# A change to a kernel

A Trainium2 kernel in raw Bass. Each change is traced through the code before it is run; then its result is given, and at the end why.

## The inputs

From the reference program:

~~~python
D_MODEL = 1024
BATCH = 1
SEQ = 512
DEPTH = 1
CHUNK = 64
Q_BLOCK = 128
GLA_HEADS = 4
GLA_DK = 128
GLA_DV = 256
GLA_RANK = 16
GLA_TAU = 16.0
GLA_QK = GLA_HEADS * GLA_DK
GLA_V = GLA_HEADS * GLA_DV
FOX_HEADS = 8
FOX_HD = 128
FOX_W = FOX_HEADS * FOX_HD
N_EXPERTS = 32
TOP_K = 4
D_FF = 1024
SWIGLU_LIMIT = 7.0
SWIGLU_ALPHA = 1.702
MOE_BLOCK = 128
LN_EPS = 1e-5
DEEPNORM_ALPHA = (2 * DEPTH) ** 0.25
DEEPNORM_BETA = (8 * DEPTH) ** -0.25
IN_SPLITS = (GLA_QK, GLA_QK, GLA_V, GLA_RANK, GLA_V, FOX_W, FOX_W, FOX_W, FOX_HEADS, D_MODEL, D_MODEL)
IN_COLS = sum(IN_SPLITS)
kernel_name = "gla_fox_gated_hybrid_moe_deepnorm"
_drawn_inputs = setup_inputs
def setup_inputs(seed: int = 0) -> dict:
    key = jax.random.key(seed)
    ks = jax.random.split(key, 24)
    L, D, E = DEPTH, D_MODEL, N_EXPERTS
    nrm = lambda k, shape: jax.random.normal(k, shape, jnp.float32)
    col_scale = np.ones((IN_COLS,), np.float32)
    off = 2 * GLA_QK
    col_scale[off:off + GLA_V] = DEEPNORM_BETA
    off = 2 * GLA_QK + GLA_V + GLA_RANK + GLA_V + 2 * FOX_W
    col_scale[off:off + FOX_W] = DEEPNORM_BETA
    w_in = nrm(ks[1], (L, D, IN_COLS)) * (D ** -0.5) * jnp.asarray(col_scale)
    return {
        "x": nrm(ks[0], (BATCH, SEQ, D)),
        "ln_in_g": 1.0 + 0.02 * nrm(ks[2], (D,)),
        "ln_in_b": 0.02 * nrm(ks[3], (D,)),
        "w_in": w_in,
        "w_gla_gate_up": nrm(ks[4], (L, GLA_RANK, GLA_QK)) * (GLA_RANK ** -0.5),
        "b_gla_gate": 1.0 + 0.5 * nrm(ks[5], (L, GLA_QK)),
        "g_gla_norm": 1.0 + 0.02 * nrm(ks[6], (L, GLA_DV)),
        "b_forget": 4.0 + 0.5 * nrm(ks[7], (L, FOX_HEADS)),
        "w_gla_proj": nrm(ks[8], (L, GLA_V, D)) * (GLA_V ** -0.5) * DEEPNORM_BETA,
        "w_fox_proj": nrm(ks[9], (L, FOX_W, D)) * (FOX_W ** -0.5) * DEEPNORM_BETA,
        "w_out": nrm(ks[10], (L, D, D)) * (D ** -0.5) * DEEPNORM_BETA,
        "ln_mix_g": 1.0 + 0.02 * nrm(ks[11], (L, D)),
        "ln_mix_b": 0.02 * nrm(ks[12], (L, D)),
        "w_router": nrm(ks[13], (L, D, E)) * (D ** -0.5),
        "b_router": 0.01 * nrm(ks[14], (L, E)),
        "w_gate_up": nrm(ks[15], (L, E, D, 2 * D_FF)) * (D ** -0.5) * DEEPNORM_BETA,
        "b_gate_up": 0.02 * nrm(ks[16], (L, E, 2 * D_FF)),
        "w_down": nrm(ks[17], (L, E, D_FF, D)) * (D_FF ** -0.5) * DEEPNORM_BETA,
        "b_down": 0.02 * nrm(ks[18], (L, E, D)),
        "ln_ffn_g": 1.0 + 0.02 * nrm(ks[19], (L, D)),
        "ln_ffn_b": 0.02 * nrm(ks[20], (L, D)),
    }
def setup_inputs(seed=0):
    import zlib
    import numpy as np
    out = dict(_drawn_inputs(seed))
    spreads = {}
    factors = {'w_gla_gate_up': 4.491,
     'g_gla_norm': 29.232,
     'b_forget': 57.112,
     'b_router': 6.92,
     'b_gate_up': 8.0,
     'b_down': 6.319,
     'ln_ffn_g': 8.042,
     'ln_ffn_b': 8.362,
     'w_fox_proj': 3.687}
    for name, (base, spread) in spreads.items():
        noise = np.random.default_rng([zlib.crc32(name.encode()), seed]).standard_normal(out[name].shape)
        drawn = base * np.exp(spread * noise) if base else spread * noise
        out[name] = __import__('jax').numpy.asarray(drawn.astype(out[name].dtype))
    for name, factor in factors.items():
        out[name] = (out[name] * factor).astype(out[name].dtype)
    return out
~~~

## The kernel

This version passes the check below. Parts that the changes do not touch are left out, as marked.

~~~python
import numpy as np
import concourse.bass as bass
from concourse import mybir
ALU = mybir.AluOpType
ACT = mybir.ActivationFunctionType
F32 = mybir.dt.float32
F32R = mybir.dt.float32r
BF16 = mybir.dt.bfloat16
I32 = mybir.dt.int32
U32 = mybir.dt.uint32
AX_X = mybir.AxisListType.X
P = 128
D = 1024
T = 512
TT = T // P
KT = D // P
# ... lines 17 to 22 left out
E = 32
# ... lines 24 to 29 left out
OVMAX = 16
# ... lines 31 to 42 left out
RAW, SPL = 4, 3
XRAW, XSPL = 6, 4
HK = KT // 2
# ... lines 46 to 57 left out
NCD = len(DENSE)
# ... lines 59 to 67 left out
GUC, DNC = KT, 4
STEPC = GUC + DNC
# ... lines 70 to 78 left out
        self.engine, self.sem, self.start, self.used = engine, sem, start, 0
# ... lines 80 to 88 left out
def build(nc, a, out):
    base = -(-nc.sbuf_base // 128) * 128
    def at(name, kb, shape, dtype=F32):
        return nc.alloc_sbuf_tensor_at(name, shape, dtype, offset=base + int(kb * 1024))
# ... lines 93 to 134 left out
    h2 = at("h2", 80, [P, TT, D])
    lnmix_g = at("lnmix_g", 160, [P, D])
    lnmix_b = at("lnmix_b", 164, [P, D])
    h2T = at("h2T", 128, [P, KT, T])
# ... lines 139 to 144 left out
    ovflag = at("ovflag", 106, [3 * E, 1])
# ... lines 146 to 164 left out
    bd = at("bd", 108, [P, D])
    row_t = at("row_t", 108, [P, D])
# ... lines 167 to 173 stand in the diff
    wlo2 = at("wlo2", 112, [P, CE], F32R)
    slots = at("slots", 124, [P, TT, P], F32R)
    slots1 = at("slots1", 126, [P, TT, P], F32R)
    xT1_hi = at("xT1_hi", 176, [P, KT, P], F32R)
    xT1_lo = at("xT1_lo", 120, [P, KT, P], F32R)
    pre = at("pre", 144, [P, 2, CE])
    xg = at("xg", 144, [P, D])
    xT_hi = at("xT_hi", 148, [P, KT, P], F32R)
    xT_lo = at("xT_lo", 152, [P, KT, P], F32R)
    gate_t = at("gate_t", 156, [P, FF])
    up_t = at("up_t", 160, [P, FF])
    act_t = at("act_t", 164, [P, FF])
    aT_hi = at("aT_hi", 168, [P, KT, P], F32R)
# ... lines 187 to 192 stand in the diff
    incl = at("incl", 193, [P, P])
    strict = at("strict", 193.5, [P, P])
# ... lines 195 to 198 left out
    w_rt = at("w_rt", 197.5, [P, KT, E])
    sm_raw = at("sm_raw", 198.5, [P, KT, RANK + FH])
    sm_hi = at("sm_hi", 199.25, [P, KT, RANK + FH], F32R)
    sm_lo = at("sm_lo", 200, [P, KT, RANK + FH], F32R)
# ... lines 203 to 233 left out
    queue = vec(4, 2)
# ... lines 235 to 241 left out
    psA = nc.alloc_psum_tensor("psA", [P, 4, 512], F32)
    psX = nc.alloc_psum_tensor("psX", [P, 4, 512], F32)
    psD, psT = psX[:, 0:2, :], psX[:, 2:4, :]
    h_dram = nc.dram_tensor("h_dram", [T, D], F32, kind="Internal").ap()
    h2_dram = nc.dram_tensor("h2_dram", [T, D], F32, kind="Internal").ap()
    list_dram = nc.dram_tensor("list_dram", [P * LE, 2], F32, kind="Internal").ap()
    acc_dram = nc.dram_tensor("acc_dram", [T, D], F32, kind="Internal").ap()
    bgu_dram = nc.dram_tensor("bgu_dram", [2, E * 2 * FF], F32R, kind="Internal").ap()
    bgu_rows = bgu_dram.rearrange("s (e c) -> s e c", e=E)
    S = nc.alloc_semaphore
# ... lines 252 to 259 left out
    bias_out = S("bias_out")
    h_norm, h_turned, hT_hi_s, hT_lo_s, h_out, h_back = (
# ... lines 262 to 270 stand in the diff
    ds_done, st_ready, go_done, otok_ready, go_turned, gla_out = (
        S("ds_done"), S("st_ready"), S("go_done"), S("otok_ready"), S("go_turned"), S("gla_out"))
# ... lines 273 to 281 left out
    pre_in = [S(f"pre_in{n}") for n in range(2)]
# ... lines 283 to 292 stand in the diff
    bd_in, gt_done, gT_ready = S("bd_in"), S("gt_done"), S("gT_ready")
# ... lines 294 to 299 left out
    gu_done, up_ev = S("gu_done"), S("up_ev")
    gate_min, silu_done, act_ready = S("gate_min"), S("silu_done"), S("act_ready")
    aturn_done, aT_hi_s, aT_lo_s = S("aturn_done"), S("aT_hi_s"), S("aT_lo_s")
# ... lines 303 to 308 stand in the diff
    none_left, match_seq = S("none_left"), S("match_seq")
# ... lines 310 to 318 left out
    def bcast(vector, n=D):
# ... lines 320 to 338 left out
    def tile_no(i, c):
        return STEPC * (i - 1) + GUC + c
    def down_used(i):
# ... lines 342 to 347 stand in the diff
        ss = c % XSPL
        return (whi[:, ss, :], wlo[:, ss, :]) if ss < SPL else (whi2[:], wlo2[:])
# ... lines 350 to 357 left out
    def logits_at(t):
        return psA[:, 2, 0:E] if t == TT - 1 else psX[:, 1, t * E:(t + 1) * E]
# ... lines 360 to 362 left out
    def _(sp):
        def load_x(t):
            sp.dma_start(xt[:, t, :], x_tiles[t]).then_inc(x_in[t], 16)
        def load_params():
# ... lines 367 to 378 left out
            sp.dma_start(bias_raw[:], a["b_gate_up"][0].rearrange("e (q c) -> (e q) c", c=512)).then_inc(bias_in, 16)
# ... lines 380 to 439 left out
        sp.wait_ge(y_out, 16 * (E - 2))
        finish(0)
        sp.wait_ge(routed, 1)
# ... lines 443 to 456 left out
    def _(pool):
# ... lines 458 to 541 left out
        def gather(tables, turned):
# ... lines 543 to 548 left out
            pool.sem_inc(gathers, 1)
            g.indirect_dma_start(xg[:], None, h2_dram, bass.IndirectOffsetOnAxis(ap=gidx[:, 0:1], axis=0),
                                 bounds_check=token_bound, oob_is_err=False).then_inc(xg_in, 16)
        def scatter(i):
            pool.wait_ge(y_ready, i + 1)
            if isinstance(i, int) and i == 0:
                pool.wait_ge(acc_out, 16 * TT)
            else:
                pool.wait_ge(y_out, 16 * i)
            pool.sem_inc(scatters, 1)
            g.indirect_dma_start(acc_dram, bass.IndirectOffsetOnAxis(ap=didx[:, 0:1], axis=0), y_t[:], None,
                                 bounds_check=token_bound, oob_is_err=False, compute_op=ALU.add).then_inc(y_out, 16)
# ... lines 561 to 566 stand in the diff
            g.dma_start(bd[32 * r:32 * (r + 1), :], a["b_down"][0]).then_inc(bd_in, 16)
        for t in range(TT):
# ... lines 569 to 572 left out
        pool.wait_ge(gu_done, 1)
        load_bgu(1)
        gather(3, 2)
        list_tile(2)
        list_tile(3)
# ... lines 578 to 584 stand in the diff
            pool.wait_ge(ridx_ready, 1)
            pool.wait_ge(stage_ready, TT + t + 1)
            pool.wait_ge(y_out, 16 * (i - 1))
            g.indirect_dma_start(acc_dram, bass.IndirectOffsetOnAxis(ap=ridx[:, t:t + 1], axis=0), h2[:, t, :], None,
                                 bounds_check=token_bound, oob_is_err=False, compute_op=ALU.add).then_inc(bias_added, 16)
# ... lines 590 to 598 stand in the diff
            scatter(i - 1)
        for i in range(1, 3 + TT):
            body(i, False)
        with pool.Fori(3 + TT, E - 2) as i:
            body(i, False)
        body(E - 2, False)
        pool.wait_ge(y_out, 16 * (E - 2))
# ... lines 606 to 620 left out
        with pool.If(count > 0):
# ... lines 622 to 624 left out
            pool.wait_ge(y_out, 16 * (E - 1))
            pool.sem_inc(scatters, 1)
            g.indirect_dma_start(acc_dram, bass.IndirectOffsetOnAxis(ap=ridx[:, 1:2], axis=0), y_t[:], None,
                                 bounds_check=token_bound, oob_is_err=False).then_inc(y_out, 16)
            with pool.Fori(0, count) as j:
                e = pool.value_load(ovtab[0:1, bass.ds(j, 1)], min_val=0, max_val=E - 1)
                gather(E + 4 + j, E + j)
                load_bgu(e)
# ... lines 633 to 637 left out
        pool.sem_inc(scatters, 1)
# ... lines 639 to 641 left out
    def _(act):
        s_ = nc.scalar
# ... lines 644 to 646 left out
        def dense_hi(c):
# ... lines 648 to 650 left out
            s_.copy(whi[:, c % SPL, :], raw[:, c % RAW, :]).then_inc(hi_ready, 1)
# ... lines 652 to 660 left out
        def x_root(t):
# ... lines 662 to 664 left out
            s_.activation(rstd[:, t:t + 1], asq[:, t:t + 1], ACT.Sqrt, bias=eps_c, scale=1.0 / D).then_inc(std_ready, 1)
        def h_hi(t):
            act.wait_ge(h_turned, t + 2)
            ps = psX[:, 2 * (t % 2):2 * (t % 2) + 2, :].rearrange("p b (k c) -> p (b k) c", k=4)
            s_.copy(hT_hi[:, :, t * P:(t + 1) * P], ps).then_inc(hT_hi_s, 1)
# ... lines 670 to 673 left out
        def row_stats(n, row, chain):
# ... lines 675 to 678 left out
            s_.activation(lstd[:, n:n + 1], lsum[:, 2 * n + 1:2 * n + 2], ACT.Sqrt, bias=eps_f,
                          scale=1.0 / D).then_inc(std_ready, 1)
        def final_stats(t, loaded, chain):
# ... lines 682 to 686 left out
            s_.activation(rstd[:, t:t + 1], asq[:, t:t + 1], ACT.Sqrt, bias=eps_f, scale=1.0 / D).then_inc(std_ready, 1)
# ... lines 688 to 694 left out
        s_.copy(lnin_g[:], psA[:, 0:2, :].rearrange("p b c -> p (b c)")).then_inc(lnin_ready, 1)
        h_hi_half(1)
        dense_hi(1)
        s_.copy(lnin_b[:], psA[:, 2:4, :].rearrange("p b c -> p (b c)")).then_inc(lnin_ready, 1)
# ... lines 699 to 707 left out
        s_.copy(sm_hi[:], sm_raw[:]).then_inc(small_hi, 1)
        act.wait_ge(bias_in, 16)
        s_.copy(bias_hi[:], bias_raw[:]).then_inc(small_hi, 1)
        def evacuate(c, half):
# ... lines 712 to 716 left out
            if kind in BY_TOKEN:
                if kind == "gv" and half == 0:
                    act.wait_ge(h_out, 16 * TT)
                for t in (2 * half, 2 * half + 1):
                    src = psA[:, t, :]
                    pair = j // 2
                    if kind == "fv":
                        ins = s_.copy(fv[:, 4 * pair:4 * pair + 4, t, :], src.rearrange("p (h c) -> p h c", h=4))
                    else:
                        ins = s_.copy({"gk": gk, "gv": gv}[kind][:, t, 512 * pair:512 * (pair + 1)], src)
                    if t % 2 == 0:
                        ins.then_inc(act_half, 1)
            else:
                i = 2 * j + half
                src = psA[:, bank, :]
# ... lines 732 to 737 left out
                elif kind == "fk":
                    ins = s_.copy(fqk[j % 2][:, 1, half, :], src)
# ... lines 740 to 744 left out
        def log_sigmoid_tail(dst, src):
            seq.link(s_.activation(dst, src, ACT.Abs))
            seq.link(s_.activation(dst, dst, ACT.Exp, scale=-1.0))
# ... lines 748 to 763 stand in the diff
                s_.copy(la_hi[:], la[:]).then_inc(la_ready, 1)
            if s in (8, 9):
# ... lines 766 to 774 left out
            if s == 11:
                act.wait_ge(tot_done, 2)
                s_.copy(decay.rearrange("p h (t j) -> p (h t) j", j=2),
# ... lines 778 to 792 left out
            if s == FSLOT:
                act.wait_ge(f_done, 1)
                s_.copy(fcum, psX[:, 0, 0:TT * FH].rearrange("p (t h) -> p t h", t=TT)).then_inc(f_evac, 1)
# ... lines 796 to 799 left out
            if 2 <= q < ATT_SLOTS + 2:
                for b, (h, t) in enumerate(attention_tiles(q - 2)):
                    act.wait_ge(at_out, 2 * (q - 2) + b + 1)
                    s_.copy(foxT[:, h, t * P:(t + 1) * P], psX[:, 2 + b, 0:P]).then_inc(at_evac, 1)
# ... lines 804 to 809 left out
            if 1 <= q < ATT_SLOTS + 1:
                for b, (h, t) in enumerate(attention_tiles(q - 1)):
                    act.wait_ge(at_turn, 2 * (q - 1) + b + 1)
                    n = P * (t + 1)
                    s_.copy(probsT[:, b, 0:n], psX[:, 2 + b, 0:n]).then_inc(at_probT, 1)
            if GRS0 <= s < GRS0 + 4:
# ... lines 816 to 819 left out
                s_.copy(gr_hi[:, pair, :], gr[:, pair, :]).then_inc(gr_hi_s, 1)
# ... lines 821 to 828 left out
        for u in range(4):
            pair = slice(2 * u, 2 * u + 2)
            s_.copy(hT_hi[:, pair, :], foxT[:, pair, :]).then_inc(fox_hi, 1)
        for c in range(NPROJ + 2, NCD):
            dense_hi(c)
        def mix_high(i):
            act.wait_ge(dve_half, 2 * (NCD - NPROJ) - KT + i + 1)
            s_.copy(mix_hi[:, i, :], mix[:, i, :]).then_inc(mix_hi_s, 1)
        for i in range(4):
            mix_high(i)
        for j in range(4):
            raw_wait(act, NCD + j)
            act.wait_ge(half_done, 2 * (NCD - SPL + j // 2 + 1))
            s_.copy(wo_high(j), raw[:, (NCD + j) % RAW, :]).then_inc(wo_hi_s, 1)
# ... lines 843 to 847 left out
        def tile_hi(slot, uses, n, c):
# ... lines 849 to 851 left out
            else:
                act.wait_ge(tile_used, n - XSPL + 1)
            s_.copy(xsplit(c)[0], xraw(slot)).then_inc(hi_ready, 1)
        def pre_hi(n):
# ... lines 856 to 860 left out
            s_.copy(xsplit(n)[0], pre[:, n, :]).then_inc(hi_ready, 1)
        def step_hi(i, c):
            tile_hi(tile_slot(c), tile_uses(i, c), tile_no(i, c), c)
        def h2_turned_out(t):
            for half in range(2):
                act.wait_ge(h2_turned, 2 * t + half + 1)
                ps = psX[:, 2 + half, :].rearrange("p (k c) -> p k c", k=4)
                s_.copy(h2T[:, 4 * half:4 * half + 4, t * P:(t + 1) * P], ps).then_inc(h2T_evac, 1)
        def logits_out(t):
# ... lines 870 to 872 left out
            s_.copy(logitsT[:], psX[:, 0, 0:P]).then_inc(lg_out, 1)
# ... lines 874 to 895 left out
        def turned_hi(done, count, dst, sem):
            act.wait_ge(done, count)
            ps = psT.rearrange("p b (k c) -> p (b k) c", k=4)
            s_.copy(dst[:], ps).then_inc(sem, 1)
# ... lines 900 to 905 stand in the diff
            s_.activation(y_t[:], psD.rearrange("p b c -> p (b c)"), ACT.Copy,
                          scale=queue[:, 0, 1:2]).then_inc(y_ready, 1)
        def y_evac(i, free, src=psD):
            act.wait_ge(tile_used, down_used(i))
# ... lines 910 to 914 left out
        s_.copy(xT_hi[:], psA[:, 0:2, :].rearrange("p b (k c) -> p (b k) c", k=4)).then_inc(xT_hi_s, 1)
# ... lines 916 to 918 left out
        s_.copy(gT[:], psX[:, 2, 0:P]).then_inc(gT_ready, 1)
        step_hi(1, 0)
        turned_hi(xt_done, 2, xT1_hi, xT_hi_s)
# ... lines 922 to 927 left out
        for c in range(XSPL + 3, STEPC):
# ... lines 929 to 934 stand in the diff
        turned_hi(aturn_done, 2, aT_hi, aT_hi_s)
# ... lines 936 to 940 left out
        def body(i):
            second = isinstance(i, int) and i == 2
            for c in range(XSPL, STEPC):
# ... lines 944 to 947 left out
                if second and c == 9:
# ... lines 949 to 954 stand in the diff
            turned_hi(aturn_done, i + 1, aT_hi, aT_hi_s)
# ... lines 956 to 958 left out
        for c in range(XSPL, STEPC):
# ... lines 960 to 966 left out
        turned_hi(aturn_done, E, xT_hi, aT_hi_s)
# ... lines 968 to 975 left out
        act.wait_ge(tile_used, down_used(E - 1))
        row_stats(1, psA[:, 0:2, :].rearrange("p b c -> p (b c)"), fin)
        act.wait_ge(last_ready, 2)
        act.wait_ge(y_out, 16 * (E - 1))
        s_.copy(y_t[:], psA[:, 0:2, :].rearrange("p b c -> p (b c)")).then_inc(y_ready, 1)
        act.wait_ge(routed, 1)
        count = act.value_load(ovtab[0:1, 2 * OVMAX:2 * OVMAX + 1], min_val=0, max_val=OVMAX)
        with act.If(count > 0):
            with act.Fori(0, count) as j:
                turned_hi(xt_done, E + 1 + j, xT_hi, xT_hi_s)
                for c in range(GUC):
                    tile_hi(c % XRAW, NMAIN // XRAW + BODY_USES * j + c // XRAW + 1, NMAIN + STEPC * j + c, c)
                silu(E + j)
                for c in range(GUC, STEPC):
                    tile_hi(c % XRAW, NMAIN // XRAW + BODY_USES * j + c // XRAW + 1, NMAIN + STEPC * j + c, c)
# ... lines 991 to 995 left out
    def _(dve):
# ... lines 997 to 1011 left out
        def h_lo(t):
            dve.wait_ge(hT_hi_s, t + 2)
            ps = psX[:, 2 * (t % 2):2 * (t % 2) + 2, :].rearrange("p b (k c) -> p (b k) c", k=4)
            cols = slice(t * P, (t + 1) * P)
            v.tensor_tensor(hT_lo[:, :, cols], ps, hT_hi[:, :, cols].bitcast(F32), ALU.subtract).then_inc(hT_lo_s, 1)
# ... lines 1017 to 1019 left out
        def first_apply():
# ... lines 1021 to 1023 left out
            for half in range(2):
                row = xt[:, 0, 512 * half:512 * (half + 1)]
                seq.link(v.scalar_tensor_tensor(row, row, mv[:, 0, 0:1], psA[:, half, :], ALU.subtract, ALU.mult))
                v.scalar_tensor_tensor(row, row, rstd[:, 0:1], psA[:, 2 + half, :], ALU.mult, ALU.add).then_inc(h_norm, 1)
# ... lines 1028 to 1066 left out
        def hook(s):
            if s == 5:
                dve.wait_ge(la_ln, 1)
                v.scalar_tensor_tensor(la[:], psX[:], 0.0, la[:], ALU.min, ALU.subtract).then_inc(la_ready, 1)
            if s == 6:
                dve.wait_ge(la_ready, 2)
                v.tensor_tensor(la_lo[:], la[:], la_hi[:].bitcast(F32), ALU.subtract).then_inc(la_ready, 1)
# ... lines 1074 to 1079 left out
            if s == 10:
                dve.wait_ge(fl_evac, 1)
# ... lines 1082 to 1184 left out
        def pre_lo(n):
            dve.wait_ge(hi_ready, NCD + n + 1)
            hi, lo = xsplit(n)
            v.tensor_tensor(lo, pre[:, n, :], hi.bitcast(F32), ALU.subtract).then_inc(lo_ready, 1)
# ... lines 1189 to 1194 left out
        def mix_half(t, half):
            cols = slice(512 * half, 512 * (half + 1))
# ... lines 1197 to 1201 left out
        def mix_norm(t):
# ... lines 1203 to 1208 left out
            for half in range(2):
                cols = slice(512 * half, 512 * (half + 1))
# ... lines 1211 to 1219 left out
        def choose(t):
# ... lines 1221 to 1230 left out
            v.tensor_reduce(member[:, t, :], hot[:, t].rearrange("p k e -> p e k"), AX_X, ALU.add).then_inc(mem_ready, 1)
            dve.wait_ge(mem_ready, t + 1)
# ... lines 1233 to 1244 left out
        def place(t):
            seq.join()
            dve.wait_ge(pos_done, t + 1)
            seq.link(v.tensor_tensor(posm[:, t, 0:E], posb[:, t, :], psX[:, 1, P + t * E:P + (t + 1) * E], ALU.add))
            v.tensor_scalar(slots[:, t, :], iota[:, 0:P], posm[:, t, 0:1], None, ALU.is_equal).then_inc(placed, 1)
# ... lines 1250 to 1258 left out
        def tile_lo(slot, n, c):
            dve.wait_ge(hi_ready, NCD + n + 1)
            hi, lo = xsplit(c)
            v.tensor_tensor(lo, xraw(slot), hi.bitcast(F32), ALU.subtract).then_inc(lo_ready, 1)
# ... lines 1263 to 1287 left out
        slot_rows(slice(1, 2), iota[:, 0:P], slots1)
# ... lines 1289 to 1292 left out
        v.tensor_tensor(xT_lo[:], psA[:, 0:2, :].rearrange("p b (k c) -> p (b k) c", k=4), xT_hi[:].bitcast(F32),
# ... lines 1294 to 1299 left out
        v.tensor_copy(gate_s[:], gate_s[:]).then_inc(vals_ready, 1)
# ... lines 1301 to 1305 left out
        def take_table(x, chain):
            dve.wait_ge(tab_done, x + 1)
            chain.mark(v.tensor_reduce(queue[:, 3, 1:2], psD[:, 0, 2:4], AX_X, ALU.add))
            if isinstance(x, int) and x <= 1:
# ... lines 1310 to 1313 left out
            dve.wait_ge(xg_in, 16 * (x - 1))
# ... lines 1315 to 1317 left out
        def turned_lo(hi_sem, count, hi, lo, sem):
            dve.wait_ge(hi_sem, count)
            ps = psT.rearrange("p b (k c) -> p (b k) c", k=4)
            v.tensor_tensor(lo[:], ps, hi[:].bitcast(F32), ALU.subtract).then_inc(sem, 1)
# ... lines 1322 to 1328 stand in the diff
                            -LIMIT, ALU.min, ALU.max).then_inc(up_ev, 1)
        def swiglu_out(i):
            dve.wait_ge(silu_done, i + 1)
            dve.wait_ge(up_ev, i + 1)
# ... lines 1333 to 1336 left out
        slot_rows(slice(2, 3), iota[:, 0:P], slots)
# ... lines 1338 to 1343 left out
        ins.then_inc(counts_in, 1)
        step_lo(1, 0)
        turned_lo(xT_hi_s, 2, xT1_hi, xT1_lo, xT_lo_s)
        shift_queue(seq)
        step_lo(1, 1)
        swiglu_in(0)
# ... lines 1350 to 1357 left out
        def body(i, chain):
            first = isinstance(i, int) and i == 1
            if first:
                slot_rows(bass.ds(i + 2, 1), iota[:, 0:P], slots)
            step_lo(i, XSPL)
            if first:
                turned_lo(aT_hi_s, 1, aT_hi, aT_lo, aT_lo_s)
# ... lines 1365 to 1377 stand in the diff
                                    ALU.mult).then_inc(ovhot_ready, 1)
            if not first:
                dve.wait_ge(y_out, 16 * (i - 1))
                chain.mark(v.tensor_copy(didx[:], lrows[:, bass.ds(i - 1, 1)]))
                chain.mark(v.tensor_copy(queue[:, 0, 1:2], ltab[:, bass.ds(i - 1, 1), 1]))
                dve.wait_ge(xg_in, 16 * (i + 1))
                chain.join()
                v.tensor_copy(gidx[:], lrows[:, bass.ds(i + 2, 1)]).then_inc(tab_ready, 1)
# ... lines 1386 to 1392 stand in the diff
            swiglu_in(i)
            turned_lo(xT_hi_s, i + 2, xT_hi, xT_lo, xT_lo_s)
# ... lines 1395 to 1415 left out
        dve.wait_ge(y_out, 16 * (E - 2))
# ... lines 1417 to 1420 left out
        step_lo(E - 1, STEPC - 3)
# ... lines 1422 to 1436 left out
        def final_norm(base, fin):
            for t in range(TT):
# ... lines 1439 to 1441 left out
                fin.link(v.scalar_tensor_tensor(row, row, anmean[:, t:t + 1], lnffn_g[:], ALU.add, ALU.mult))
                v.scalar_tensor_tensor(row, row, rstd[:, t:t + 1], lnffn_b[:], ALU.mult, ALU.add).then_inc(fin_ready, 1)
        def row_norm(n, src, row, fin):
            dve.wait_ge(std_ready, 3 * TT + n + 1)
            fin.link(v.reciprocal(lstd[:, n:n + 1], lstd[:, n:n + 1]))
            fin.link(v.scalar_tensor_tensor(row, src, lmean[:, n:n + 1], lnffn_g[:], ALU.add, ALU.mult))
# ... lines 1448 to 1455 left out
        row_norm(1, psA[:, 0:2, :].rearrange("p b c -> p (b c)"), up_t[:], fin)
        start = seq.used
        count = dve.value_load(ovtab[0:1, 2 * OVMAX:2 * OVMAX + 1], min_val=0, max_val=OVMAX)
        with dve.If(count > 0):
            with dve.Fori(0, count) as j:
                chain = Steps(dve, dve_seq, start + (DVE_OV_LINKS + 1) * j)
                e = dve.value_load(ovtab[0:1, bass.ds(j, 1)], min_val=0, max_val=E - 1)
                first = dve.value_load(ovtab[0:1, bass.ds(j + OVMAX, 1)], min_val=P, max_val=3 * P)
                dve.wait_ge(y_out, 16 * (E + j))
                slot_rows(bass.ds(e, 1), iota[:, bass.ds(first, P)], slots)
# ... lines 1466 to 1469 left out
                v.tensor_scalar(gidx[:], psD[:, 0, 0:1], BIG, None, ALU.add).then_inc(tab_ready, 1)
# ... lines 1471 to 1477 stand in the diff
                turned_lo(aT_hi_s, E + 1 + j, aT_hi, aT_lo, aT_lo_s)
                dve.wait_ge(y_out, 16 * (E + j + 1))
                ov_used = chain.used
            dve.sem_inc(over_done, 1)
# ... lines 1482 to 1484 left out
    def _(pe):
        mm = nc.tensor.matmul
        def passes(dst, stat, mov, first, last):
            (sh, sl), (mh, ml) = stat, mov
            mm(dst, sh, mh, start=first, stop=False)
            mm(dst, sh, ml, start=False, stop=False)
            return mm(dst, sl, mh, start=False, stop=last)
        def turn(dst, src, done):
            for k in range(KT):
# ... lines 1494 to 1502 left out
        for b in range(4):
            row = slice(32 * b, 32 * b + 1)
            ins = mm(psA[:, b, :], ones[row, :], ln_rows[row, :], start=True, stop=True)
# ... lines 1506 to 1537 left out
        def chunk_half(c, half):
# ... lines 1539 to 1553 left out
            hiv = whi[:, ss, :].rearrange("p (k c) -> p k c", k=KT)
            lov = wlo[:, ss, :].rearrange("p (k c) -> p k c", k=KT)
# ... lines 1556 to 1560 left out
            else:
                dst = psA[:, bank, :]
                col = slice(half * P, (half + 1) * P)
                for k in range(KT):
                    ins = passes(dst, (hiv[:, k, col], lov[:, k, col]), (moving[0][:, k, :], moving[1][:, k, :]),
                                 k == 0, k == KT - 1)
            ins.then_inc(half_done, 1)
        def hook(s):
            if s == 3:
                pe.wait_ge(small_hi, 1)
                pe.wait_ge(small_lo, 1)
# ... lines 1572 to 1592 stand in the diff
                    mm(psX[:, t, :], suffix[:], la_hi[:, t, :], start=True, stop=False)
                    mm(psX[:, t, :], suffix[:], la_lo[:, t, :], start=False, stop=True).then_inc(suf_done, 1)
# ... lines 1595 to 1604 left out
            if GLA0 <= s < GLA0 + 3 * GH:
                h, part = divmod(s - GLA0, 3)
                if part == 0:
# ... lines 1608 to 1613 left out
                    for n in range(NCH):
                        rows = slice(CHUNK * (n % 2), CHUNK * (n % 2 + 1))
# ... lines 1616 to 1619 left out
                if part == 1:
                    pe.wait_ge(st_ready, h + 1)
                    for n in range(NCH):
                        rows = slice(CHUNK * (n % 2), CHUNK * (n % 2 + 1))
# ... lines 1624 to 1719 left out
        def turn_h2(t, half):
# ... lines 1721 to 1723 left out
            for k in range(4):
                cols = slice((4 * half + k) * P, (4 * half + k + 1) * P)
# ... lines 1726 to 1737 left out
        def turn_logits(t):
# ... lines 1739 to 1741 left out
            elif t >= 1:
                pe.wait_ge(mem_ready, t)
            if 1 <= t < TT - 1:
                pe.wait_ge(placed, t)
# ... lines 1746 to 1748 left out
        def positions(t):
            pe.wait_ge(mem_ready, t + 1)
# ... lines 1751 to 1753 left out
            mm(dst, strict[:], member[:, t, :], start=t == 0, stop=True).then_inc(pos_done, 1)
        def pick(t):
            pe.wait_ge(placed, t + 1)
            if t == 0:
                pe.wait_ge(wo_evac, 2 * (TT - 1))
            for k in range(KT):
                ins = mm(psA[:, k // 4, (k % 4) * P:(k % 4 + 1) * P], h2[:, t, k * P:(k + 1) * P],
                         slots[:, t, :].bitcast(F32), start=t == 0 and k % 4 == 0, stop=t == TT - 1 and k % 4 == 3,
                         skip_group_check=True)
# ... lines 1763 to 1766 left out
        for t in range(TT):
            if t >= 2:
                pe.wait_ge(wo_evac, 2 * (t - 1))
            for j in range(4):
                hi = wo_high(j).rearrange("p (k c) -> p k c", k=HK)
                lo = raw_lo[:, (NCD + j) % RAW, :].rearrange("p (k c) -> p k c", k=HK)
# ... lines 1773 to 1810 left out
        def table(x, e):
            if isinstance(x, int) and x == 0:
                pe.wait_ge(vals_ready, 1)
# ... lines 1814 to 1816 left out
            src = slots1 if isinstance(x, int) and x == 1 else slots
# ... lines 1818 to 1820 left out
        def overflow_counts():
# ... lines 1822 to 1840 stand in the diff
            for b in range(4):
                if after_first and b == 2:
                    pe.wait_ge(up_ev, 1)
                cols = slice(b * 512, (b + 1) * 512)
                ins = passes(psA[:, b, :], (parts[0][:, c, :], parts[1][:, c, :]), (hi[:, cols], lo[:, cols]), c == 0,
                             False)
            ins.then_inc(tile_used, 1)
        def first_tile():
            tile_ready(0)
            hi, lo = xsplit(0)
            pe.wait_ge(xT_hi_s, 1)
            for b in (2, 3, 0, 1):
                if b == 0:
                    pe.wait_ge(xT_lo_s, 1)
                cols = slice(b * 512, (b + 1) * 512)
                mm(psA[:, b, :], xT_hi[:, 0, :], hi[:, cols], start=True, stop=False)
                mm(psA[:, b, :], xT_hi[:, 0, :], lo[:, cols], start=False, stop=False)
            for b in range(4):
                ins = mm(psA[:, b, :], xT_lo[:, 0, :], hi[:, b * 512:(b + 1) * 512], start=False, stop=False)
            ins.then_inc(tile_used, 1)
        def gate_up_bias(i):
            pe.wait_ge(bgu_in, 32 * (i + 1))
            for b in range(4):
                rows = slice(32 * b, 32 * b + 2)
                ins = mm(psA[:, b, :], ones_r[rows, :], bgu[rows, :], start=False, stop=True)
            ins.then_inc(gu_done, 1)
        def down(n, c, q, dst=psD, parts=(aT_hi, aT_lo), opened=False):
            tile_ready(n)
            hi, lo = xsplit(c)
            for kk in range(2):
                k = 2 * q + kk
                for b in range(2):
                    cols = slice(kk * D + b * 512, kk * D + (b + 1) * 512)
                    ins = passes(dst[:, b, :], (parts[0][:, k, :], parts[1][:, k, :]), (hi[:, cols], lo[:, cols]),
                                 k == 0 and not opened, k == KT - 1)
            ins.then_inc(tile_used, 1)
        def gate_bias(half):
            for t in range(TT):
                rows = slice(E * t, E * (t + 1))
                mm(psX[:, t, :], gT[rows, :], bd[rows, 512 * half:512 * (half + 1)], start=True,
                   stop=True).then_inc(stage_done, 1)
        def turn_x(x):
            pe.wait_ge(xg_in, 16 * x)
# ... lines 1884 to 1892 left out
        for c in range(1, GUC):
            gate_up(c, c, (xT_hi, xT_lo))
# ... lines 1895 to 1904 left out
        gate_up_bias(0)
        pe.wait_ge(tab_ready, 2)
        table(2, 2)
        def body(i):
            first = isinstance(i, int) and i == 1
            second = isinstance(i, int) and i == 2
            split_ready(xT_hi_s, xT_lo_s, i + 1)
# ... lines 1912 to 1920 stand in the diff
                    if c == 4:
# ... lines 1922 to 1924 left out
                if c == GUC - 2:
                    if first:
# ... lines 1927 to 1934 left out
                    gate_bias(0)
# ... lines 1936 to 1942 stand in the diff
            turn_x(i + 1)
            if first:
                pe.wait_ge(tab_ready, i + 3)
                pe.wait_ge(routed, 1)
            else:
                pe.wait_ge(y_ready, i - 1)
            for q in range(DNC):
                down(tile_no(i, GUC + q), GUC + q, q)
            turn_a(i, i + 1)
        body(1)
        body(2)
# ... lines 1954 to 1967 stand in the diff
                pe.wait_ge(match_seq, 3)
                turn_a(E - 1, E - 1)
            down(tile_no(E - 1, GUC + q), GUC + q, q)
        def add_rows(stat, rows, first):
            for b in range(2):
                mm(psA[:, b, :], stat[:], rows[:, b * 512:(b + 1) * 512], start=first, stop=False)
        pe.wait_ge(up_ev, E)
# ... lines 1975 to 1977 left out
        for q in range(DNC):
            down(tile_no(E, q), q, q, psA[:, 0:2, :], (xT_hi, xT_lo), True)
# ... lines 1980 to 1983 left out
        with pe.If(count > 0):
            with pe.Fori(0, count) as j:
# ... lines 1986 to 1988 left out
                turn_x(E + j)
# ... lines 1990 to 1996 stand in the diff
                    down(NMAIN + STEPC * j + GUC + q, GUC + q, q)
    block.__exit__(None, None, None)
_INS = ['x', 'ln_in_g', 'ln_in_b', 'w_in', 'w_gla_gate_up', 'b_gla_gate', 'g_gla_norm', 'b_forget', 'w_gla_proj',
        'w_fox_proj', 'w_out', 'ln_mix_g', 'ln_mix_b', 'w_router', 'b_router', 'w_gate_up', 'b_gate_up', 'w_down',
        'b_down', 'ln_ffn_g', 'ln_ffn_b']
def kernel(**inputs):
# ... lines 2003 to 2011 left out
    out = nc.dram_tensor("out_h", (1, T, D), F32, kind="ExternalOutput").ap()
# ... lines 2013 to 2015 left out
~~~

## The check

Each version is built for the chip and then run in the instruction-level simulator with its race detector on. The run must end, and the outputs must be finite and agree with the reference within bounds. A version can fail by a data race, a semaphore race, a deadlock, NaN or inf, wrong values, a read of memory that it has not written, or a refusal by the build. The simulator fills memory that was never written with NaN and refuses most reads of bytes that still belong to an earlier tile.

## Change 1, to the kernel above

~~~diff
--- before.py
+++ after.py
@@ -167,7 +167,7 @@
     ridx = at("ridx", 191.78125, [P, TT], U32)
     match = at("match", 104, [P, P])
     tokens = at("tokens", 104.5, [P, P])
-    lnffn_g = at("lnffn_g", 120, [P, D])
+    lnffn_g = at("lnffn_g", 203, [P, D])
     lnffn_b = at("lnffn_b", 172, [P, D])
     raw2 = at("raw2", 128, [P, XRAW - RAW, CE])
     whi2 = at("whi2", 96, [P, CE], F32R)
@@ -187,6 +187,8 @@
     y_t = at("y_t", 176, [P, D])
     bgu = at("bgu", 180, [P, 512], F32R)
     aT_lo = at("aT_lo", 184, [P, KT, P], F32R)
+    bias_row = at("bias_row", 182, [P, 512])
+    bias_all = at("bias_all", 120, [P, 4, 512])
     acc = at("acc", 80, [P, TT, D])
     ident = at("ident", 192, [P, P])
     suffix = at("suffix", 192.5, [P, P], F32R)
@@ -262,9 +264,9 @@
         S("h_norm"), S("h_turned"), S("hT_hi_s"), S("hT_lo_s"), S("h_out"), S("h_back"))
     half_done = S("half_done")
     act_half, dve_half = S("act_half"), S("dve_half")
-    small_done, smT_evac = S("small_done"), S("smT_evac")
-    fl_done, fl_evac = S("fl_done"), S("fl_evac")
-    gate_pre, la_ln, la_ready = S("gate_pre"), S("la_ln"), S("la_ready")
+    smT_evac = S("smT_evac")
+    fl_evac = S("fl_evac")
+    low_product, la_ln, la_ready = S("low_product"), S("la_ln"), S("la_ready")
     suf_done, kd_exp, kd_mul = S("suf_done"), S("kd_exp"), S("kd_mul")
     tot_done, dec_ready, lsf_ln, lsf_ready = S("tot_done"), S("dec_ready"), S("lsf_ln"), S("lsf_ready")
     lsf_in = S("lsf_in")
@@ -283,10 +285,9 @@
     early_done, early_ready = S("early_done"), S("early_ready")
     blank_ready, list_blank, list_rows, list_out, ltab_in = (
         S("blank_ready"), S("list_blank"), S("list_rows"), S("list_out"), S("ltab_in"))
-    counts_in, placed, vals_ready, counts_done = S("counts_in"), S("placed"), S("vals_ready"), S("counts_done")
-    mem_ready, pos_done, flag_ready, pre_done, ovhot_ready, ovlist_done, routed = (
-        S("mem_ready"), S("pos_done"), S("flag_ready"), S("pre_done"), S("ovhot_ready"),
-        S("ovlist_done"), S("routed"))
+    counts_in, placed, vals_ready, ov_product = S("counts_in"), S("placed"), S("vals_ready"), S("ov_product")
+    mem_ready, pos_done, flag_ready, ovhot_ready, routed = (
+        S("mem_ready"), S("pos_done"), S("flag_ready"), S("ovhot_ready"), S("routed"))
     slot_ready, tab_done, tab_ready = S("slot_ready"), S("tab_done"), S("tab_ready")
     xg_in, xt_done, xT_hi_s, xT_lo_s = S("xg_in"), S("xt_done"), S("xT_hi_s"), S("xT_lo_s")
     tile_used = S("tile_used")
@@ -303,6 +304,8 @@
     y_ready, y_out = S("y_ready"), S("y_out")
     gathers, scatters = S("gathers"), S("scatters")
     bgu_in = S("bgu_in")
+    brow_in, bias_spread, seeded = S("brow_in"), S("bias_spread"), S("seeded")
+    spreads = S("spreads")
     acc_in = [S(f"acc_in{t}") for t in range(TT)]
     acc_out, last_in, last_ready, last_out = S("acc_out"), S("last_in"), S("last_ready"), S("last_out")
     fin_ready, fin_out, over_done = S("fin_ready"), S("fin_out"), S("over_done")
@@ -342,6 +345,8 @@
         if not isinstance(i, int):
             return STEPC * i + 2 * GUC + DNC
         return STEPC * i + 2 * GUC + DNC if i < E - 1 else NMAIN
+    def gu_used(i):
+        return STEPC * i + DNC
     def xraw(slot):
         return raw[:, slot, :] if slot < RAW else raw2[:, slot - RAW, :]
     def xsplit(c):
@@ -561,6 +566,20 @@
         def load_bgu(e):
             for part in range(2):
                 g.dma_start(bgu[part:P:32, :], bgu_rows[part, e, :].rearrange("(n c) -> n c", c=512)).then_inc(bgu_in, 16)
+        def load_row(e):
+            pool.wait_ge(bias_spread, 4 * (e - 2))
+            g.dma_start(bias_row[0:P:32, :], a["b_gate_up"][0][e].rearrange("(n c) -> n c", c=512)).then_inc(brow_in, 16)
+        def spread_row(e):
+            pool.wait_ge(brow_in, 16 * (e - 1))
+            pool.wait_ge(xg_in, 16 * e)
+            if isinstance(e, int) and e == 2:
+                pool.wait_ge(gu_done, 2)
+            else:
+                pool.wait_ge(y_out, 16 * (e - 2))
+                pool.wait_ge(seeded, e - 2)
+            pool.sem_inc(spreads, 1)
+            for n in range(4):
+                g.partition_broadcast(bias_all[:, n, :], bias_row[32 * n:32 * n + 1, :]).then_inc(bias_spread, 1)
         load_bgu(0)
         gather(None, None)
         for r in range(TT):
@@ -578,7 +597,8 @@
         pool.wait_ge(list_out, 16 * TT * TOPK)
         g.dma_start(ltab[:], list_dram.rearrange("(p e) c -> p e c", p=P)).then_inc(ltab_in, 16)
         pool.wait_ge(routed, 1)
-        pool.wait_ge(gu_done, 2)
+        g.dma_start(bias_row[0:P:32, :], a["b_gate_up"][0][2].rearrange("(n c) -> n c", c=512)).then_inc(brow_in, 16)
+        spread_row(2)
         g.dma_start(lnffn_g[:], bcast(a["ln_ffn_g"][0])).then_inc(lnffn_in, 16)
         g.dma_start(lnffn_b[:], bcast(a["ln_ffn_b"][0])).then_inc(lnffn_in, 16)
         def add_bias(t, i):
@@ -590,9 +610,10 @@
             pool.wait_ge(bias_added, 16 * (t + 1))
         def body(i, last):
             if not last:
-                pool.wait_ge(gu_done, i + 1)
-                load_bgu(i + 1)
+                if not isinstance(i, int) or i >= 2:
+                    spread_row(i + 1)
                 if not isinstance(i, int) or i < E - 2:
+                    load_row(i + 2)
                     gather(i + 3, i + 2)
             if isinstance(i, int) and 3 <= i < 3 + TT:
                 add_bias(i - 3, i)
@@ -748,16 +769,16 @@
             return s_.activation(dst, dst, ACT.Ln, bias=1.0)
         def hook(s):
             if s == 3:
-                act.wait_ge(small_done, 1)
+                act.wait_ge(low_product, 1)
                 for r in range(TT):
                     rows = slice(32 * r, 32 * r + RANK + FH)
                     ins = s_.copy(smT[rows, :], psX[0:RANK + FH, 2, r * P:(r + 1) * P])
                 ins.then_inc(smT_evac, 1)
             if s == 4:
-                act.wait_ge(fl_done, 1)
+                act.wait_ge(low_product, 2)
                 s_.copy(fl[:], psX[:, :, 0:FH]).then_inc(fl_evac, 1)
             if s == 5:
-                act.wait_ge(gate_pre, 1)
+                act.wait_ge(low_product, 3)
                 log_sigmoid_tail(la[:], psX[:]).then_inc(la_ln, 1)
             if s == 6:
                 act.wait_ge(la_ready, 1)
@@ -900,6 +921,10 @@
         def silu(i):
             act.wait_ge(gate_min, i + 1)
             s_.activation(act_t[:], gate_t[:], ACT.Silu, scale=SLOPE).then_inc(silu_done, 1)
+        def seed(e):
+            act.wait_ge(up_ev, e)
+            act.wait_ge(bias_spread, 4 * (e - 1))
+            s_.copy(psA[:], bias_all[:]).then_inc(seeded, 1)
         def y_evac_over(j, free):
             act.wait_ge(tile_used, NMAIN + STEPC * j + STEPC)
             act.wait_ge(tab_ready, free)
@@ -929,6 +954,7 @@
             step_hi(1, c)
         turned_hi(xt_done, 3, xT_hi, xT_hi_s)
         silu(1)
+        seed(2)
         for c in range(XSPL):
             step_hi(2, c)
         y_evac(0, 4)
@@ -949,6 +975,7 @@
                     stage(1)
             turned_hi(xt_done, i + 2, xT_hi, xT_hi_s)
             silu(i)
+            seed(i + 1)
             for c in range(XSPL):
                 step_hi(i + 1, c)
             y_evac(i - 1, i + 3)
@@ -1322,7 +1349,15 @@
         def by_pair(tile):
             return tile.rearrange("t (q k p) -> t q k p", p=P, k=2)
         def swiglu_in(i):
-            dve.wait_ge(gu_done, i + 1)
+            if isinstance(i, int) and i < 2:
+                dve.wait_ge(gu_done, i + 1)
+            else:
+                dve.wait_ge(tile_used, gu_used(i))
+            clip(i)
+        def swiglu_in_over(j):
+            dve.wait_ge(gu_done, 3 + j)
+            clip(E + j)
+        def clip(i):
             v.tensor_scalar(by_pair(gate_t), psA[:, 0:2, :].rearrange("t b (q p k) -> t (b q) k p", p=P, k=2), LIMIT,
                             None, ALU.min).then_inc(gate_min, 1)
             v.tensor_scalar(by_pair(up_t), psA[:, 2:4, :].rearrange("t b (q p k) -> t (b q) k p", p=P, k=2), LIMIT,
@@ -1365,13 +1400,13 @@
             for c in range(XSPL + 1, XSPL + 5):
                 step_lo(i, c)
                 if first and c == XSPL + 2:
-                    dve.wait_ge(counts_done, 1)
+                    dve.wait_ge(ov_product, 1)
                     v.tensor_scalar(ovflag[:], psX[0:3 * E, 1, 0:1], ovbase[0:3 * E], None,
                                     ALU.is_gt).then_inc(flag_ready, 1)
                     dve.wait_ge(flag_ready, 1)
                     v.tensor_copy(ovpre[:], ovflag[:]).then_inc(flag_ready, 1)
                 if first and c == XSPL + 3:
-                    dve.wait_ge(pre_done, 1)
+                    dve.wait_ge(ov_product, 2)
                     v.tensor_copy(ovpre[:], psX[0:3 * E, 1, 1:2]).then_inc(ovhot_ready, 1)
                     dve.wait_ge(ovhot_ready, 1)
                     v.tensor_scalar(ovhot[:], iota[0:3 * E, 0:OVMAX], ovpre[:], ovflag[:], ALU.is_equal,
@@ -1386,7 +1421,7 @@
             else:
                 shift_queue(chain)
                 take_table(i + 2, chain)
-                dve.wait_ge(ovlist_done, 1)
+                dve.wait_ge(ov_product, 3)
                 v.tensor_copy(ovtab[:], psX[0:1, 1, 4:4 + 2 * OVMAX + 1]).then_inc(routed, 1)
             for c in range(XSPL + 5, STEPC):
                 step_lo(i, c)
@@ -1471,7 +1506,7 @@
                 turned_lo(xT_hi_s, E + 1 + j, xT_hi, xT_lo, xT_lo_s)
                 for c in range(GUC):
                     tile_lo(c % XRAW, NMAIN + STEPC * j + c, c)
-                swiglu_in(E + j)
+                swiglu_in_over(j)
                 swiglu_out(E + j)
                 for c in range(GUC, STEPC):
                     tile_lo(c % XRAW, NMAIN + STEPC * j + c, c)
@@ -1572,21 +1607,21 @@
                 for k in range(KT):
                     ins = passes(psX[0:RANK + FH, 2, :], (sm_hi[:, k, :], sm_lo[:, k, :]),
                                  (hT_hi[:, k, :], hT_lo[:, k, :]), k == 0, k == KT - 1)
-                ins.then_inc(small_done, 1)
+                ins.then_inc(low_product, 1)
             if s == 4:
                 pe.wait_ge(smT_evac, 1)
                 for t in range(TT):
                     rows = slice(32 * t, 32 * t + RANK + FH)
                     ins = mm(psX[:, t, 0:FH], smT[rows, :], ident[rows, 32 * t + RANK:32 * t + RANK + FH],
                              start=True, stop=True)
-                ins.then_inc(fl_done, 1)
+                ins.then_inc(low_product, 1)
             if s == 5:
                 pe.wait_ge(fl_evac, 1)
                 pe.wait_ge(params_in, 192)
                 for t in range(TT):
                     rows = slice(32 * t, 32 * (t + 1))
                     ins = mm(psX[:, t, :], smT[rows, :], w_up[rows, :], start=True, stop=True)
-                ins.then_inc(gate_pre, 1)
+                ins.then_inc(low_product, 1)
             if s in (8, 9):
                 pe.wait_ge(la_ready, 3)
                 for t in (2 * (s - 8), 2 * (s - 8) + 1):
@@ -1822,19 +1857,29 @@
             pe.wait_ge(counts_in, 1)
             for t in range(TT):
                 ins = mm(psX[0:3 * E, 1, 0:1], member3[:, t, :], ones[:, 0:1], start=t == 0, stop=t == TT - 1)
-            ins.then_inc(counts_done, 1)
+            ins.then_inc(ov_product, 1)
         def overflow_ranks():
             pe.wait_ge(flag_ready, 2)
-            mm(psX[0:3 * E, 1, 1:2], strict[0:3 * E, 0:3 * E], ovflag[:], start=True, stop=True).then_inc(pre_done, 1)
+            mm(psX[0:3 * E, 1, 1:2], strict[0:3 * E, 0:3 * E], ovflag[:], start=True, stop=True).then_inc(ov_product, 1)
         def overflow_list():
             pe.wait_ge(ovhot_ready, 2)
             mm(psX[0:1, 1, 4:4 + OVMAX], ovexp[0:3 * E], ovhot[:], start=True, stop=True)
             mm(psX[0:1, 1, 4 + OVMAX:4 + 2 * OVMAX], ovbase[0:3 * E], ovhot[:], start=True, stop=True)
             mm(psX[0:1, 1, 4 + 2 * OVMAX:5 + 2 * OVMAX], ovflag[:], ones[0:3 * E, 0:1], start=True,
-               stop=True).then_inc(ovlist_done, 1)
+               stop=True).then_inc(ov_product, 1)
         def tile_ready(n):
             pe.wait_ge(hi_ready, NCD + n + 1)
             pe.wait_ge(lo_ready, NCD + n + 1)
+        def gate_up_seeded(n, c):
+            tile_ready(n)
+            hi, lo = xsplit(c)
+            for b in range(4):
+                cols = slice(b * 512, (b + 1) * 512)
+                mm(psA[:, b, :], xT_hi[:, c, :], hi[:, cols], start=False, stop=False, skip_group_check=True)
+                mm(psA[:, b, :], xT_hi[:, c, :], lo[:, cols], start=False, stop=False, skip_group_check=True)
+                ins = mm(psA[:, b, :], xT_lo[:, c, :], hi[:, cols], start=False, stop=c == KT - 1,
+                         skip_group_check=True)
+            ins.then_inc(tile_used, 1)
         def gate_up(n, c, parts, after_first=False):
             tile_ready(n)
             hi, lo = xsplit(c)
@@ -1912,9 +1957,12 @@
             if first:
                 pe.wait_ge(gate_min, 1)
             else:
-                pe.wait_ge(up_ev, i)
+                pe.wait_ge(seeded, i - 1)
             for c in range(GUC):
-                gate_up(tile_no(i, c), c, (xT1_hi, xT1_lo) if first else (xT_hi, xT_lo), first and c == 0)
+                if first:
+                    gate_up(tile_no(i, c), c, (xT1_hi, xT1_lo), c == 0)
+                else:
+                    gate_up_seeded(tile_no(i, c), c)
                 if first:
                     if c == 2:
                         turn_a(0, 1)
@@ -1936,7 +1984,8 @@
                 if second and c == 5:
                     pe.wait_ge(stage_ready, TT)
                     gate_bias(1)
-            gate_up_bias(i)
+            if first:
+                gate_up_bias(i)
             if second:
                 pe.wait_ge(stage_ready, 2 * TT)
             split_ready(aT_hi_s, aT_lo_s, i)
@@ -1954,14 +2003,13 @@
         with pe.Fori(3, E - 1) as i:
             body(i)
         split_ready(xT_hi_s, xT_lo_s, E)
-        pe.wait_ge(up_ev, E - 1)
+        pe.wait_ge(seeded, E - 2)
         for c in range(GUC):
-            gate_up(tile_no(E - 1, c), c, (xT_hi, xT_lo))
+            gate_up_seeded(tile_no(E - 1, c), c)
             if c == 2:
                 split_ready(aT_hi_s, aT_lo_s, E - 1)
                 pe.wait_ge(match_seq, 1)
                 mm(psT[:, 0, 0:P], ones[:], tokens[:], start=True, stop=True).then_inc(match_seq, 1)
-        gate_up_bias(E - 1)
         pe.wait_ge(y_ready, E - 2)
         for q in range(DNC):
             if q == DNC - 1:
@@ -1990,7 +2038,7 @@
                 split_ready(xT_hi_s, xT_lo_s, E + 1 + j)
                 for c in range(GUC):
                     gate_up(NMAIN + STEPC * j + c, c, (xT_hi, xT_lo))
-                gate_up_bias(E + j)
+                gate_up_bias(2 + j)
                 turn_a(E + j, E + j)
                 split_ready(aT_hi_s, aT_lo_s, E + 1 + j)
                 for q in range(DNC):
~~~

### Trace

1. Hunks in order.
- lnffn_g moves from 120 to 203 KiB (4 KiB).
- bias_row takes 182..184 KiB. bias_all takes 120..128 KiB ([P,4,512] fp32 = 8 KiB).
- small_done, fl_done and gate_pre merge into low_product. counts_done, pre_done and ovlist_done merge into ov_product.
- New semaphores are brow_in, bias_spread, seeded and spreads.
- gu_used(i) = STEPC*i + DNC.
- Pool gains load_row and spread_row (partition_broadcast). bgu is no longer loaded for experts 2..E-1.
- ACT gains seed(e), which writes psA.
- DVE's swiglu_in waits on tile_used from i = 2. swiglu_in_over is new.
- PE gains gate_up_seeded (all start=False). gate_up_bias remains only for experts 0 and 1 and the overflow, there indexed 2+j.

2. Semaphore count. Six names become two (-4) and four are added (+4), so the use of semaphores is unchanged.

3. Merged low_product. PE increments it at s = 3, 4, 5, and ACT waits for 1, 2, 3. The second PE step waits `smT_evac`, which follows ACT's wait for 1. The third waits `fl_evac`, which follows ACT's wait for 2. No wait can be met by a wrong increment. For ov_product, the ranks wait `flag_ready` 2, produced after DVE's wait for 1. The list waits `ovhot_ready` 2, produced after the wait for 2. Both chains are strict.

4. Space and lifetime. bias_all 120..128 covers xT1_lo (120..124), slots (124..126) and slots1 (126..128). Could spread_row(2) overwrite live data? Pool has first waited `routed` 1, and spread_row(2) waits `gu_done` 2. DVE sends routed after take_table(3), which waits tab_done 4, so PE's last main-loop read of slots is complete. slots1 was read for table 1, earlier still. xT1_lo is read by body(1)'s gate_up, and gu_done 2 sits on a later PE matmul; the Trainium skill says matmuls complete in program order. In the main loop slots is rewritten only under `if first`. The overflow rewrites it after y_out 16*(E+j), long after the last seed. wlo2 ends at 120 and h2T and raw2 start at 128, so neither edge is crossed.

5. bias_row lies between bgu (180..182) and aT_lo (184..188); y_t ends at 180. lnffn_g at 203..207 lies above sm_lo, which ends at 200.75, and within about 208 KiB usable if base is small. The vec offsets in lines 203 to 233 are left out, so freedom of 203..207 cannot be confirmed here.

6. bias_row by trips. Expert 2's row is loaded before the loop, brow_in 16. spread_row(2) waits 16*(2-1) = 16. Pool body(1) does no spread; load_row(3) waits bias_spread 4*1 = 4, the end of spread 2, then brow_in becomes 32. body(2): spread_row(3) waits 32, then load_row(4) waits 8. Middle trip i = 10: spread_row(11) waits 160, which is loads 2..11. Last: body(E-2) spreads E-1 after 16*(E-2), with E-2 loads issued, and loads no more. Each row is fully landed before it is read and fully read before it is replaced.

7. bias_all against seed. ACT's seed(e) waits bias_spread 4*(e-1): 4 for e=2, 8 for e=3, 4*(E-2) for E-1. spread_row(e) waits seeded e-2: for e=3 that is 1, the end of seed(2). Read and overwrite alternate in both directions.

8. Does spread_row close a cycle?
- Pool body(i) waits xg_in 16*(i+1). turn_x(x) waits 16*x, and expert 0 comes through `pick`, so expert x's gather is number x. Expert i+1's gather was issued in body(i-1), or before the loop for expert 2.
- y_out 16*(i-1) needs scatters 0..i-2, and the last was issued in body(i-1). Its DMA needs nothing further from Pool.
- seeded i-1 needs seed(i) in ACT body(i-1), which needs spread_row(i), done in Pool body(i-1).
- First trip: seed(2) waits for spread 2, which needs gu_done 2. ACT prepares all of step 1's tiles up to STEPC before seed(2), so PE can reach gu_done 2. `routed` comes from DVE and PE within body(1), also independent of seed(2).

No cycle is found.

9. The removed wait `gu_done, i + 1` guarded bgu. Main-loop bgu loads stop after expert 1, so that guard's object is gone. gather keeps its own arguments (tables, turned), and xg and gidx do not depend on the removed wait.

10. psA ordering. seed(e) waits up_ev e, so clips 0..e-1 have read psA. PE body(i) waits seeded i-1, which is seed(i); E-1 waits E-2, the final count. PE's older up_ev wait is implied through ACT. Between gate-up and seed PE uses psX (psD, psT), so ACT's four-bank write meets no PE write in psA.

11. Are the written bits set when start=False lands on the seed? The Trainium skill states that ScalarE writes leave the bits alone and that a matmul without first_mm overwrites where the bit is clear. Body(1)'s gate_up uses start at c == 0 on each of four banks, over 128 output partitions and 512 columns. This clears and then sets every bit. Later main-loop matmuls on psA have start=False, and the visible start=True matmuls go to psX. The bits stay set through E-1, and products add onto the bias. The skill's warning about nonzero seeds concerns clear bits, which does not apply. add_rows comes after up_ev E, and overflow gate_up starts afresh.

12. gu_used. Expert 0 has 8 tiles, and tile_no(i,7) = 12(i-1)+15, so the count after it is 12i+4 = STEPC*i + DNC. For i=2 that is 28: 8, then body(1)'s 12, then 8. For E-1 it is likewise the end of gate-up, before the down tiles. DVE cannot read early, and tile_used rides the final matmul.

13. Overflow counts. bgu_in is 64 after experts 0 and 1. Overflow j brings 96+32j, and gate_up_bias(2+j) waits 32*(3+j): equal. gu_done then reaches 3+j, which swiglu_in_over waits for. Pool's lines 633 to 637 are left out.

14. Values and operands. Chunk n of row e lands on partition 32n and is broadcast to bias_all[:, n, :], the same 512-column chunk that bgu fed to bank n. It stays fp32. Seed's copy is 2048 fp32 per partition, SBUF to PSUM, legal for ScalarE. Pool touches only SBUF. The Trainium skill does not state partition_broadcast's operand limits; source rows 32, 64 and 96 are its unusual point. The row DMA has a contiguous 512-element last dim, and register indexing of DRAM by expert mirrors load_bgu.

15. Weighing. No fault follows from the printed lines. The residual doubts are lnffn_g's new home and partition_broadcast's source row. The riskiest new access is the accumulation onto ACT-written psA, closed by body(1)'s `c == 0` start on all four banks plus `pe.wait_ge(seeded, i - 1)`. The version is expected to pass.

Verdict before the run: it passes the check (chance of passing: 77 in 100).

### Result

The version passed the check. It also gave the right result on a Trainium2 chip.

## Why change 1 passed

A near version failed with a data race:

~~~text
RaceCondition: Serialization hazard (Pool instruction with Q7 core 2 reading SBUF partitions 32-47 then Pool instruction with Q7 core 0 reading SBUF partitions 32-47): the earlier instruction completes at semaphore $197 >= 48 and engine Pool has only waited for $197 >= 32 when the current instruction issues; two Q7 cores both reading, or both writing, the same 16 SBUF partitions at the same time can corrupt data and hang the Pool engine (seen on trn2 hardware). Make the Pool engine wait for the earlier instruction's completion before it issues the current one.
Earlier instruction:
[cut]
~~~

From that version to this one:

~~~diff
--- before.py
+++ after.py
@@ -572,7 +572,9 @@
         def spread_row(e):
             pool.wait_ge(brow_in, 16 * (e - 1))
+            pool.wait_ge(xg_in, 16 * e)
             if isinstance(e, int) and e == 2:
                 pool.wait_ge(gu_done, 2)
             else:
+                pool.wait_ge(y_out, 16 * (e - 2))
                 pool.wait_ge(seeded, e - 2)
             pool.sem_inc(spreads, 1)
@@ -609,4 +611,6 @@
         def body(i, last):
             if not last:
+                if not isinstance(i, int) or i >= 2:
+                    spread_row(i + 1)
                 if not isinstance(i, int) or i < E - 2:
                     load_row(i + 2)
@@ -615,6 +619,4 @@
                 add_bias(i - 3, i)
             scatter(i - 1)
-            if not last and (not isinstance(i, int) or i < E - 2):
-                spread_row(i + 2)
         for i in range(1, 3 + TT):
             body(i, False)
~~~

The easiest place to break was the new `g.partition_broadcast(bias_all[:, n, :], bias_row[32 * n:32 * n + 1, :])` beside Pool's indirect DMAs. By the message's rule, cores count from the operand's start. For `n` = 1 core 0 therefore reads partitions 32-47, which core 2 reads in an operand starting at partition 0. Pool must first wait for the earlier instruction to complete.

The near version spread at the end of `body`, right after `gather(i + 3, i + 2)` and `scatter(i - 1)`, without waiting for either. Likely pair: `body(1)`'s gather for expert 3, which finishes at `xg_in` 48, and `spread_row(3)`. Pool's 32 fits `take_table(3)`'s `xg_in` wait, inherited through `routed`. The message names neither instruction.

Here `spread_row(2)` stands before the loop, and from e = 3 on `spread_row(e)` opens `body(e - 1)`. Gathers up to expert e have been issued, and `pool.wait_ge(xg_in, 16 * e)` covers them all. Scatters 0 to e-3 have been issued, and `pool.wait_ge(y_out, 16 * (e - 2))` covers them. In the other direction, `load_row` waits `4 * (e - 2)` on `bias_spread` before the next gather. Within `body(E - 2)` the last spread is followed only by `scatter(E - 3)`, whose `y_ready` comes after `seed(E - 1)` on ACT.

The accumulation also holds: body(1)'s `c == 0` start leaves the written bits set.

The trace in hindsight. The forecast was right. The reasons are incomplete, though. Steps 8 and 11 carried the verdict: no cycle, and the seed added to. Step 8 took the `xg_in` and `y_out` waits only as possible deadlock inputs and never asked what they protect. Step 14 named source rows 32, 64 and 96 as unusual but did not set them against core 0 and the neighbouring gather and scatter. Steps 5 and 13 rested in part on left-out lines. The passing run settles, for this build, the broadcast operand and the new place of `lnffn_g`.

To carry over. When a Pool compute instruction whose operand starts above partition 0 is added near gathers or scatters, count which of them are still in flight and check that Pool waits for their full completion counts before issuing it.
